# A change to a kernel

A Trainium2 kernel in raw Bass. Each change is traced through the code before it is run; then its result is given, and at the end why.

## The inputs

From the reference program:

~~~python
D_MODEL = 1024
BATCH = 1
SEQ = 1024
DEPTH = 2
CHUNK = 64
HEAD_DIM = 64
N_HEADS = D_MODEL // HEAD_DIM
A_BLOCK = 128
A_GROUP_CH = 128
A_WIDTH = D_MODEL
A_GROUPS = A_WIDTH // A_GROUP_CH
B_HEADS = N_HEADS
IDX_HEADS = 8
IDX_DIM = 64
TOPK_MAX = 256
Q_BLOCK = 128
C_HEADS = N_HEADS
C_KV_HEADS = N_HEADS // 8
WINDOW = 128
WINDOW_CHUNKS = WINDOW // CHUNK
N_BUCKETS = 32
MAX_DISTANCE = 128
D_FF = 4 * D_MODEL
EPS = 1e-6
N_EVEN = (DEPTH + 1) // 2
N_ODD = DEPTH // 2
EVEN_IN_WIDTHS = (A_WIDTH, A_WIDTH, B_HEADS * HEAD_DIM, HEAD_DIM, HEAD_DIM,
                  IDX_HEADS * IDX_DIM, IDX_DIM, IDX_HEADS)
EVEN_OUT_WIDTH = A_WIDTH + B_HEADS * HEAD_DIM
ODD_IN_WIDTH = C_HEADS * HEAD_DIM + 2 * C_KV_HEADS * HEAD_DIM
kernel_name = "hybrid_streaming_gmlp_dsa_swa_block"
_drawn_inputs = setup_inputs
def setup_inputs(seed: int = 0) -> dict:
    key = jax.random.key(seed)
    ks = jax.random.split(key, 16)
    f32 = jnp.float32
    nrm = lambda k, shape, scale: jax.random.normal(k, shape, f32) * scale
    return {
        "x": nrm(ks[0], (BATCH, SEQ, D_MODEL), 1.0),
        "rel_bias": nrm(ks[1], (N_BUCKETS, N_HEADS), 0.5),
        "norm_g": 1.0 + nrm(ks[2], (DEPTH, 4, D_MODEL), 0.05),
        "ffn_w1": nrm(ks[3], (DEPTH, D_MODEL, D_FF), D_MODEL ** -0.5),
        "ffn_w2": nrm(ks[4], (DEPTH, D_FF, D_MODEL), D_FF ** -0.5),
        "ab_w_in": nrm(ks[5], (N_EVEN, D_MODEL, sum(EVEN_IN_WIDTHS)), D_MODEL ** -0.5),
        "ab_w_out": nrm(ks[6], (N_EVEN, EVEN_OUT_WIDTH, D_MODEL), EVEN_OUT_WIDTH ** -0.5),
        "a_w_s": nrm(ks[7], (N_EVEN, A_GROUPS, A_BLOCK, A_BLOCK), A_BLOCK ** -0.5),
        "a_b_s": 1.0 + nrm(ks[8], (N_EVEN, A_GROUPS, A_BLOCK), 0.01),
        "a_ln_g": 1.0 + nrm(ks[9], (N_EVEN, A_WIDTH), 0.05),
        "a_ln_b": nrm(ks[10], (N_EVEN, A_WIDTH), 0.02),
        "c_w_in": nrm(ks[11], (N_ODD, D_MODEL, ODD_IN_WIDTH), D_MODEL ** -0.5),
        "c_w_out": nrm(ks[12], (N_ODD, C_HEADS * HEAD_DIM, D_MODEL), (C_HEADS * HEAD_DIM) ** -0.5),
        "c_sinks": nrm(ks[13], (N_ODD, C_HEADS), 1.0),
    }
def setup_inputs(seed=0):
    import zlib
    import numpy as np
    out = dict(_drawn_inputs(seed))
    spreads = {}
    factors = {}
    for name, (base, spread) in spreads.items():
        noise = np.random.default_rng([zlib.crc32(name.encode()), seed]).standard_normal(out[name].shape)
        drawn = base * np.exp(spread * noise) if base else spread * noise
        out[name] = __import__('jax').numpy.asarray(drawn.astype(out[name].dtype))
    for name, factor in factors.items():
        out[name] = (out[name] * factor).astype(out[name].dtype)
    return out
~~~

## The kernel

This version passes the check below. Parts that the changes do not touch are left out, as marked.

~~~python
import math
import numpy as np
import concourse.bass as bass
from concourse import mybir
F32 = mybir.dt.float32
F32R = mybir.dt.float32r
ALU = mybir.AluOpType
ACT = mybir.ActivationFunctionType
P = 128
T = 1024
D = 1024
FF = 4 * D
HD = 64
HEADS = 16
IDX_HEADS = 8
TOPK = 256
CHUNK = 64
NB = T // P
KT = D // P
GROUPS = 8
HG = 4
EPS = 1e-6
COL_U, COL_V, COL_Q, COL_K, COL_IQ = 0, 1024, 2048, 3072, 3200
COL_IKW = 3656
IKW0 = 56
REL_SPAN = 384
BASE_KB = 16512
NEG_OUT = -1.0e38
NEG_SEL = -3.0e38
MASKED = 1.0e30
FAR = 1.0e38
N_P0 = 6
T_AV = N_P0
T_Q = T_AV + 8
T_U = T_Q + 8
T_O0 = T_U + 8
T_F0 = T_O0 + 16
T_P1 = T_F0 + 64
T_O1 = T_P1 + 10
T_F1 = T_O1 + 8
T_END = T_F1 + 64
LOOK = 3
A_N0 = 0
A_P0 = A_N0 + 16
A_SM = A_P0 + 12
A_Q = A_SM + 6
A_U = A_Q + 16
A_N1 = A_U + 16
A_F0 = A_N1 + 16
A_N2 = A_F0 + 64
A_P1 = A_N2 + 16
A_SM1 = A_P1 + 20
A_N3 = A_SM1 + 2
A_F1 = A_N3 + 16
B_AV = 0
B_SV = B_AV + 32
# ... lines 57 to 60 left out
B_END = B_F1 + 256
A_NORM = [A_N0, A_N1, A_N2, A_N3]
B_DONE = [0, B_F0, B_O1, B_F1, B_END]
SCORES = [(b + e, h) for b in range(2, NB, 2) for h in range(IDX_HEADS) for e in range(2)]
# ... lines 65 to 67 left out
POOL_H = 6
EXP_LAG = [1, 1]
LEAD = [1, 1]
CREDIT = 8
def mask_off(b):
    return P * (b * (b + 1) // 2)
def program(nc, x, rel_bias, norm_g, gain_cols, w1, w2, w_in, w_out, w_s, b_s, ln_g, ln_b,
            c_in, c_out, sinks, ident_c, onehot_c, out):
    def at(name, shape, dt, off):
        return nc.alloc_sbuf_tensor_at(name, shape, dt, offset=BASE_KB + off)
    K = 1024
    used = [0]
    def const(name, shape, dt=F32):
        size = int(np.prod(shape[1:])) * 4
        o = used[0]
        used[0] += (size + 31) // 32 * 32
        assert used[0] <= 8 * K, used[0]
        return at(name, shape, dt, o)
    gb = const("gain_rows", [P, 1024])
    ident = const("ident", [P, P])
    gcol = const("gain_cols", [P, 4, KT])
    ones = const("ones", [P, P])
    ones_r = const("ones_r", [33, P], F32R)
    epst = const("eps", [P, 1])
    epsq = const("eps_quarter", [P, 1])
    iwk = const("index_weights", [P, NB, IDX_HEADS])
    gsum = const("gelu_sums", [P, NB, 4])
    gs2 = const("gelu_sums2", [P, NB, 2])
    negmu = const("neg_mean", [P, NB])
    sqv = const("sq_dev", [P, NB])
    sdv = const("std_v", [P, NB])
    rsv = const("rstd_v", [P, NB])
    nmr = const("neg_mean_rstd", [P, NB])
    ssa = const("sumsq_a", [P, NB])
    sda = const("std_a", [P, NB])
    rsa = const("rstd_a", [P, NB])
    ssb = const("sumsq_b", [P, NB])
    sdb = const("std_b", [P, NB])
    rsb = const("rstd_b", [P, NB])
    nw1 = const("newton1", [P, NB])
    nw2 = const("newton2", [P, NB])
    m8 = const("max8", [P, 2, 8])
    mx = const("row_min", [P, 2, 2, 4])
    nmx = const("row_min_all", [P, 2, 4])
    sinkb = const("sink_rows", [P, HEADS])
    nsink = const("neg_sinks", [P, HEADS])
    esk = const("sink_exp", [P, 2, 4])
    snk = const("sink_less_max", [P, 2, 4])
    rsum = const("prob_sums", [P, 2, 4])
    rinv = const("prob_inv", [P, 2, 4])
    relb = const("rel_bias_sb", [32, HEADS])
    wraw = at("w_raw", [P, 4, 1024], F32, 8 * K)
    whl = at("w_split", [P, 4, 2, 1024], F32R, 24 * K)
    XT0 = 56 * K
    D0 = 120 * K
    xt = at("xn_T", [P, 2, KT, T], F32R, XT0)
    hid = at("hidden", [P, 4, 2, T], F32R, D0)
    hf = at("h_or_xn", [P, NB, D], F32, D0)
    acc = at("acc", [P, NB, D], F32, D0 + 32 * K)
    rl2 = at("relu_h", [P, 2, 512], F32, D0 + 64 * K)
    sq2 = at("sq_h", [P, 2, 512], F32, D0 + 68 * K)
    hres = at("h_in", [P, 4, D], F32, D0 + 64 * K)
    junk = at("junk", [P, 1024], F32, D0 + 80 * K)
    masks = at("masks", [P, mask_off(NB)], F32, D0)
    iq2 = at("iq_split", [P, IDX_HEADS, T], F32R, D0 + 18 * K)
    ik2 = at("ik_split", [P, 2, T], F32R, D0 + 50 * K)
    rl = at("relu_scores", [P, 2, T], F32, D0 + 58 * K)
    vT = at("v_T", [HD, T], F32, D0 + 58 * K)
    iwT = at("iw_T", [8, T], F32, D0 + 62 * K)
    k2st = at("k_stage", [P, 2, T], F32R, D0 + 66 * K)
    vhl = at("v_stage", [P, 2, NB, HD], F32R, D0 + 74 * K)
    wsT = at("w_s_T", [P, 2, GROUPS, P], F32R, D0 + 78 * K)
    oh = at("onehot", [32, 2, REL_SPAN], F32, D0 + 4 * K)
    lines = at("bias_lines", [48, REL_SPAN], F32, D0 + 86 * K)
    qraw = at("q_raw", [P, 2, 512], F32, D0 + 18 * K)
    q2eo = at("q_split", [P, 2, 2, 512], F32R, D0 + 22 * K)
    gv = at("gelu_v", [P, NB, D], F32, D0 + 30 * K)
    bs2 = at("b_s_split", [33, T], F32R, D0 + 26 * K)
    vln = at("v_ln_split", [P, 2, NB, P], F32R, D0 + 62 * K)
    gu = at("gate_u", [P, T], F32, D0 + 70 * K)
    svs = at("sv_sb", [P, T], F32, D0 + 74 * K)
    aohl = at("a_out_split", [P, 2, T], F32R, D0 + 18 * K)
    wsraw = gb
    ls = at("logits", [P, 2, 4, T], F32, XT0)
    bias = at("bias", [P, HEADS, 2 * P], F32, XT0 + 32 * K)
    k2 = at("k_split", [P, 2, T], F32R, XT0 + 48 * K)
    v2 = at("v_split", [P, 2, NB, HD], F32R, XT0 + 56 * K)
    mb = at("mask_bias", [P, 2, 4, 2 * P], F32, D0 + 18 * K)
    qst = at("q_tile", [P, 4, 4, P], F32R, D0 + 60 * K)
    pT = at("probs_T", [P, 4, 2, 512], F32R, D0 + 30 * K)
    rec = at("rec_den", [HD, 2, 512], F32, D0 + 26 * K)
    osb = at("attn_out", [HD, 2, 512], F32, D0 + 48 * K)
    ohl = at("attn_out_split", [HD, 2, 2, 512], F32R, D0 + 52 * K)
    bsraw = at("b_s_rows", [33, T], F32, D0 + 74 * K)
    qst1 = at("q_tile1", [P, 4, 4, P], F32R, XT0 + 48 * K)
    q2eo1 = at("q_split1", [P, 2, 2, 512], F32R, D0 + 76 * K)
    k2b = at("k_split1", [P, 2, 2, T], F32R, D0 + 60 * K)
    v2b = at("v_split1", [P, 2, 2, NB, HD], F32R, XT0 + 56 * K)
    vT1 = at("v_T1", [P, T], F32, D0 + 16 * K)
    mask1 = at("mask1", [P, 2 * P], F32, D0 + 84 * K)
    ps = nc.alloc_psum_tensor("ps", [P, 8, 512], F32)
    hd = nc.dram_tensor("h_scratch", (T, D), F32, kind="Internal").ap()
    q2d = nc.dram_tensor("q_scratch", (HG * NB, P, 4, P), F32, kind="Internal").ap()
    catd = nc.dram_tensor("cat_scratch", (16, P, 2, T), F32, kind="Internal").ap()
    k2d = nc.dram_tensor("k_scratch", (P, 2, T), F32, kind="Internal").ap()
    vd = nc.dram_tensor("v_scratch", (P, 2, NB, HD), F32, kind="Internal").ap()
    lined = nc.dram_tensor("line_scratch", (2, HEADS, P, REL_SPAN), F32, kind="Internal").ap()
    cat_heads = catd.rearrange("k (e d) l t -> d (k e) l t", d=HD)
    def S(name):
        return nc.alloc_semaphore(name)
    passed = {nc.vector.engine: S("passed_v"), nc.gpsimd.engine: S("passed_p"), nc.tensor.engine: S("passed_t")}
    w_raw = [S(f"w_raw{i}") for i in range(4)]
    w_hi, w_lo = S("w_hi"), S("w_lo")
    a_full, a_free = S("a_full"), S("a_free")
    b_full, b_free = S("b_full"), S("b_free")
    a_hi = S("a_hi")
    c_ld, ws_ld, oh_ld = S("c_ld"), S("ws_ld"), S("oh_ld")
    bs_ld = S("bs_ld")
    setup = S("setup")
    h_ld = [S(f"h_ld{t}") for t in range(NB)]
    gb_ld = S("gb_ld")
# ... lines 189 to 192 left out
    v_ch, a_ch, p_ch = S("v_chain"), S("a_chain"), S("p_chain")
    kv_sp, line_sp = S("kv_spill"), S("line_spill")
    sc_full, sc_free, rl_used = S("sc_full"), S("sc_free"), S("rl_used")
    tk = S("topk")
    mask_ok = S("mask_ok")
    q_hi, q_lo = S("q_hi"), S("q_lo")
    q_sp = [S("q_spill0"), S("q_spill1")]
    ln_mu, ln_sq, ln_nm, ln_ok = S("ln_mu"), S("ln_sq"), S("ln_nm"), S("ln_ok")
# ... lines 201 to 218 left out
    def tile_done(n):
# ... lines 220 to 237 left out
        return (a_full, A_F1 + 8 * i + 2 * (j + 1)) if j < 4 else (b_full, B_F1 + 32 * i + 16 * ((j - 4) // 2 + 1))
    def own_wait(eng):
        eng.sem_inc(passed[eng.engine], 1)
    def split_hi(act, n0, i=0, steps=(8, 32)):
        if n0 >= T_END:
            return
        act.wait_ge(w_raw[n0 % 4], 16 * (n0 // 4 + 1) + 32 * i)
        if n0 >= 4:
            sem, count = tile_done(n0 - 4)
            act.wait_ge(sem, count + i * (steps[0] if sem is a_full else steps[1]))
        nc.scalar.activation(whl[:, n0 % 4, 0, :], wraw[:, n0 % 4, :], ACT.Copy).then_inc(w_hi, 1)
    def split_lo(pool, n0, i=0):
        if n0 >= T_END:
            return
        pool.wait_ge(w_hi, n0 + 1 + 8 * i)
        nc.gpsimd.tensor_tensor(whl[:, n0 % 4, 1, :], wraw[:, n0 % 4, :],
                                whl[:, n0 % 4, 0, :].bitcast(F32), ALU.subtract).then_inc(w_lo, 1)
# ... lines 255 to 258 left out
    def load_tile(sp, n0, src, i=0):
        if n0 >= 4:
            sp.wait_ge(w_lo, n0 - 3 + 8 * i)
        dst = wraw[:, n0 % 4, :]
        if len(src.shape) == 3:
            dst = dst.rearrange("p (k m) -> p k m", k=KT)
        sp.dma_start(dst, src).then_inc(w_raw[n0 % 4], 16)
# ... lines 266 to 285 left out
    NORM_TILE = [None, T_F0 + 2, T_P1 + 2, T_F1 + 2]
    def mm(out_ap, stat, mov, start, stop):
        return nc.tensor.matmul(out_ap, stat, mov, start=start, stop=stop)
# ... lines 289 to 320 left out
    def transpose_xn(pe, s):
        for th in range(2):
            pe.wait_ge(n_x, 8 * s + 4 * (th + 1))
            for kt in range(KT):
                f = A_NORM[s] + 8 * th + kt
                if f >= 4:
                    pe.wait_ge(a_free, f - 3)
                for j in range(4):
                    last = nc.tensor.transpose(ps[:, f % 4, j * P:(j + 1) * P],
                                               hf[:, 4 * th + j, kt * P:(kt + 1) * P], ident[:])
                last.then_inc(a_full, 1)
    def looped(eng, n, body, peel):
        if n - peel > 0:
            with eng.Fori(0, n - peel, 1) as i:
                body(i)
        for i in range(n - peel, n):
            body(i)
    LAYERS = [dict(tf=T_F0, af=A_F0, bf=B_F0, to=T_O0, bo=B_O0, chunks=8, stage=1, f0=0),
              dict(tf=T_F1, af=A_F1, bf=B_F1, to=T_O1, bo=B_O1, chunks=4, stage=3, f0=64)]
    def attn(layer):
        keys = KEYS1 if layer else KEYS0
        cst, pos, c, q = [], [], 0, 0
        for b in range(NB):
            cst.append(c)
            pos.append(q)
            c += keys[b]
            q += 2 if layer else keys[b]
        return keys + keys[0:1], cst + [c], pos, c, q
    def c_user(layer, b, st, ring):
        keys, cst, pos, ctot, ptot = attn(layer)
        seq = []
        for it in (-1, 0):
            for bb in range(NB):
                for ss in range(keys[bb]):
                    seq.append((it * ptot + pos[bb] + ss, it * ctot + cst[bb] + ss))
        me = pos[b] + st
        prev = [off for p_, off in seq if p_ < me and p_ % ring == me % ring]
        return prev[-1]
    STEP_L = 5 * NB
    def l_logits(b, j):
        return 5 * b - 1 + j
    def l_dens(b, last_step):
        return STEP_L - 1 if last_step and b == NB - 1 else 5 * b + 8
    def l_base(layer):
        return 1 + layer * (HG * STEP_L + 1)
    def sp_norm(sp, s):
# ... lines 367 to 375 left out
        row = norm_g[(s - 1) // 2, 1 + 2 * ((s - 1) % 2), :]
        sp.dma_start(gb[:], bcast(row, 1024)).then_inc(gb_ld, 16)
        if s % 2 == 0:
            sp.wait_ge(f_lo, CREDIT + 32 * s)
        src = x if s == 1 else hd
        def load_h(t):
            sp.dma_start(hres[:, t % 4, :], src[t * P:(t + 1) * P, :]).then_inc(h_ld[t], 16)
        for t in range(4):
            load_h(t)
        for t in range(NB):
# ... lines 386 to 389 left out
            sp.dma_start(dst[t * P:(t + 1) * P, :], acc[:, t, :]).then_inc(h_st, 16)
    def bcast(row, n):
        return bass.AP(row.tensor, row.offset, [[0, P], [1, n]])
    def sp_attn(sp, layer):
        g0 = 32 * layer
        def body(i, last_step=False):
            for b in range(NB):
                if last_step and b == NB - 2:
                    sp.wait_ge(l_free, CREDIT + l_base(layer) + l_logits(NB - 1, 3) + 1 + STEP_L * i)
                    for e in range(2 if layer else 0):
                        sp.wait_ge(o_sp[e], 16 + 512 + 128)
                    load_units(sp, 0)
                spill(i, b, i, g0 + b)
        def spill(i, b, hg, g):
            sp.wait_ge(ol_ok, CREDIT + g + 1 + 8 * i)
            first = (2 * hg if layer else 2 * hg + 8) * 2
            for l in range(2):
                sp.dma_start(cat_heads[:, bass.ds(first, 4), l, b * P:(b + 1) * P],
                             ohl[:, b % 2, l, :].bitcast(F32).rearrange("p (j t) -> p j t", j=4)).then_inc(o_sp[b % 2], 16)
# ... lines 409 to 411 left out
    def toeplitz(l, h, n):
        return bass.AP(lined.tensor, (l * HEADS + h) * P * REL_SPAN + P - 1,
                       [[REL_SPAN - 1, P], [P * REL_SPAN, n], [1, 2 * P]])
    def sp_ffn(sp, lay, L):
        def body(i):
            for j in range(8):
                if j < 4:
                    load_tile(sp, L["tf"] + 4 + j, w2[lay][bass.ds(i * 512 + j * P, P), :], i)
                elif not isinstance(i, int):
                    load_tile(sp, L["tf"] + 4 + j, w1v[lay, :, :, bass.ds(i * 512 + 512 + (j - 4) * P, P)], i)
                elif L["tf"] == T_F0:
                    load_tile(sp, T_P1 + j - 4, tile_src(T_P1 + j - 4))
        looped(sp, 8, body, 1)
    def load_units(sp, c):
        sp.dma_start(hid[:, 2 * (c % 2):2 * (c % 2) + 2].bitcast(F32).rearrange("p k l t -> p k (l t)"),
                     catd[2 * c:2 * c + 2].rearrange("k p l t -> p k (l t)")).then_inc(cat_ld[c % 2], 16)
    def sp_out(sp, L):
        for c in range(L["chunks"]):
            if c >= 2:
                sp.wait_ge(b_full, L["bo"] + 16 * (c - 1))
            if c:
                load_units(sp, c)
            for n in (L["to"] + 2 * c + 4, L["to"] + 2 * c + 5):
                load_tile(sp, n, tile_src(n))
    def sp_program(sp):
        def load_gain(g):
            sl = gb[:, 256 * (g % 4):256 * (g % 4) + 256]
            sp.dma_start(sl[:, 0:P], bcast(ln_g[g * P:(g + 1) * P], P)).then_inc(lg_ld[g % 4], 16)
            sp.dma_start(sl[:, P:2 * P], bcast(ln_b[g * P:(g + 1) * P], P)).then_inc(lg_ld[g % 4], 16)
# ... lines 441 to 447 left out
        sp.wait_ge(a_free, A_Q)
        sp.dma_start(k2d, k2st[:].bitcast(F32)).then_inc(kv_sp, 16)
        sp.dma_start(vd, vhl[:].bitcast(F32)).then_inc(kv_sp, 16)
        for l in range(2):
# ... lines 452 to 499 left out
        sp.wait_ge(h_st, 128 * 4)
    def spill_q(sp, f, sem, count, buf):
        m, th = divmod(f, 2)
        sp.wait_ge(sem, count)
        r0 = (m // 2) * NB + 4 * th
        for e in range(2):
            j = (2 * m) % 4 + e
            for l in range(2):
                sp.dma_start(q2d[r0:r0 + 4, l * HD:(l + 1) * HD, j, :].rearrange("b p t -> p b t"),
                             buf[e * HD:(e + 1) * HD, f % 2, l, :].bitcast(F32).rearrange("p (b t) -> p b t", b=4)
                             ).then_inc(q_sp[f % 2], 16)
    def pool_program(pool):
# ... lines 512 to 525 left out
        pool.wait_ge(b_free, B_AV + 32)
        nc.gpsimd.tensor_tensor(gs2[:], gsum[:, :, 0:2], gsum[:, :, 2:4], ALU.add).then_inc(p_ch, 1)
        pool.wait_ge(p_ch, 1)
        nc.gpsimd.tensor_tensor(negmu[:], gs2[:, :, 0], gs2[:, :, 1], ALU.add).then_inc(p_ch, 1)
        pool.wait_ge(p_ch, 2)
        nc.gpsimd.tensor_scalar(negmu[:], negmu[:], -1.0 / D, None, ALU.mult).then_inc(ln_mu, 1)
        def gains(g):
            vg = gv[:, :, g * P:(g + 1) * P]
            sl = gb[:, 256 * (g % 4):256 * (g % 4) + 256]
            pool.wait_ge(lg_ld[g % 4], 32 * (g // 4 + 1))
            nc.gpsimd.tensor_tensor(vg, vg, sl[:, 0:P].unsqueeze(1).to_broadcast([P, NB, P]), ALU.mult).then_inc(p_ch, 1)
            pool.wait_ge(p_ch, 3 + g)
            nc.gpsimd.tensor_tensor(vg, vg, sl[:, P:2 * P].unsqueeze(1).to_broadcast([P, NB, P]), ALU.add).then_inc(vl_f, 1)
        for m in range(8):
            if m == 5:
# ... lines 541 to 548 left out
        for g in range(GROUPS):
# ... lines 550 to 564 left out
            pool.wait_ge(b_free, B_SV + 2 * (g + 1))
            nc.gpsimd.tensor_tensor(gu[:], svs[:], gu[:], ALU.mult).then_inc(ao_f, 1)
            pool.wait_ge(ao_hi, g + 1)
            nc.gpsimd.tensor_tensor(aohl[:, 1], gu[:], aohl[:, 0].bitcast(F32), ALU.subtract).then_inc(ao_lo, 1)
# ... lines 569 to 573 left out
        for n in range(T_P1, T_O1):
            split_lo(pool, n + LOOK)
            if n == T_P1 + 1:
                pool.wait_ge(a_free, A_P1)
                nc.gpsimd.memset(mask1[:], 0.0).then_inc(p_ch, 1)
                pool.wait_ge(p_ch, 11)
                nc.gpsimd.memset(mask1[0:HD, 0:HD], MASKED).then_inc(p_ch, 1)
                pool.wait_ge(p_ch, 12)
                nc.gpsimd.memset(mask1[0:HD, 3 * HD:4 * HD], MASKED).then_inc(p_ch, 1)
                pool.wait_ge(p_ch, 13)
                nc.gpsimd.memset(mask1[HD:P, 0:2 * HD], MASKED).then_inc(at_set, 1)
                pool.wait_ge(at_set, 1)
        pool_attn(pool, 1)
# ... lines 587 to 590 left out
    def pool_attn(pool, layer):
# ... lines 592 to 597 left out
        else:
            pool.wait_ge(at_ld0, 16)
            pool.wait_ge(ao_sp, 16 * GROUPS)
            pool.wait_ge(mask_ok, 2)
        def mask_bias(i, b):
            bb = b % NB
            wn = min(2, bb + 1) * P
            end = mask_off(bb) + (bb + 1) * P
            m = mask1[:, 2 * P - wn:2 * P] if layer else masks[:, end - wn:end]
            if b >= 2:
                pool.wait_ge(l_free, CREDIT + l_base(layer) + l_logits(b - 2, 3) + 1 + STEP_L * i)
                own_wait(pool)
            nc.gpsimd.tensor_tensor(mb[:, b % 2, :, 0:wn], bias[:, bass.ds(4 * (i + b // NB), 4), 2 * P - wn:2 * P],
                                    m.unsqueeze(1).to_broadcast([P, 4, wn]), ALU.add).then_inc(mb_ok, 1)
        def body(i, last_step=False):
            for b in range(NB):
                more = b + 2 < NB or not last_step
                if more:
                    mask_bias(i, b + 2)
                g = g0 + b
                pool.wait_ge(mb_ok, g0 + (b + 3 if more else NB) + 8 * i)
                pool.wait_ge(oh_ok, g + 1 + 8 * i)
                nc.gpsimd.tensor_tensor(ohl[:, b % 2, 1, :], osb[:, b % 2, :], ohl[:, b % 2, 0, :].bitcast(F32),
                                        ALU.subtract).then_inc(ol_ok, 1)
                pool.wait_ge(ol_ok, CREDIT + g + 1 + 8 * i)
        mask_bias(0, 0)
        mask_bias(0, 1)
        if layer == 0:
            pool.wait_ge(mask_ok, 8)
            pool.wait_ge(at_ld, 16)
        with pool.Fori(0, HG - 1, 1) as i:
            body(i)
        body(HG - 1, True)
    def pool_norm(pool, s):
        for t in range(POOL_H):
            pool.wait_ge(h_ld[t], 16 * (s + 1))
            pool.wait_ge(n_y, 8 * (s - 1) + t + 1)
            nc.gpsimd.tensor_tensor(acc[:, t, :], acc[:, t, :], hres[:, t % 4, :], ALU.add).then_inc(n_h, 1)
        if s < 4:
            split_lo(pool, NORM_TILE[s])
    def pool_out(pool, L):
        for n in range(L["to"], L["tf"] - 1):
            split_lo(pool, n + LOOK)
    def pool_ffn(pool, L):
        s = 2 if L["tf"] == T_F0 else 4
        pool.wait_ge(h_st, 128 * (s - 1))
        pool.wait_ge(n_x, 8 * s)
        nc.gpsimd.memset(acc[:, :, :], 0.0).then_inc(acc0, 1)
        with pool.Fori(0, 7, 1) as i:
            for j in range(8):
                split_lo(pool, L["tf"] + j + LOOK, i)
        for j in range(7):
            split_lo(pool, L["tf"] + 56 + j + LOOK)
    def act_program(act):
        chain = [0]
        def link(ins):
            chain[0] += 1
            ins.then_inc(a_ch, 1)
            act.wait_ge(a_ch, chain[0])
        jk = [0]
        def squares(src, ss, t):
            nc.scalar.activation(junk[:], src, ACT.Square, scale=0.5 * D ** -0.5, accum_out=ss[:, t:t + 1]).then_inc(n_jk, 1)
            jk[0] += 1
            act.wait_ge(n_jk, jk[0])
        def norm(s):
            def stage_a(p):
                for t in (2 * p, 2 * p + 1):
                    act.wait_ge(b_free, B_DONE[s] - 16 + 2 * t + 2)
                    squares(acc[:, t, :], ssa, t)
                ps_ = slice(2 * p, 2 * p + 2)
                nc.scalar.activation(sda[:, ps_], ssa[:, ps_], ACT.Sqrt, bias=epsq[:, 0:1]).then_inc(n_sa, 1)
            def stage_b(p):
                for t in (2 * p, 2 * p + 1):
                    act.wait_ge(n_h, 8 * (s - 1) + t + 1)
                    squares(acc[:, t, :], ssb, t)
                ps_ = slice(2 * p, 2 * p + 2)
                nc.scalar.activation(sdb[:, ps_], ssb[:, ps_], ACT.Sqrt, bias=epsq[:, 0:1]).then_inc(n_sb, 1)
            def scale(p):
                act.wait_ge(n_rb, 4 * (s - 1) + p + 1)
                for t in (2 * p, 2 * p + 1):
                    nc.scalar.activation(hf[:, t, :], acc[:, t, :], ACT.Copy, scale=rsb[:, t:t + 1]).then_inc(n_x, 1)
# ... lines 679 to 751 left out
        for cp in range(4):
            split_hi(act, T_AV + 2 * cp + LOOK)
            for t in range(NB):
                f = B_AV + 8 * cp + t
                act.wait_ge(b_full, f + 1)
                nc.scalar.activation(gv[:, t, cp * 256:(cp + 1) * 256], ps[:, 4 + f % 4, 0:256], ACT.Gelu,
                                     accum_out=gsum[:, t, cp:cp + 1]).then_inc(b_free, 1)
            split_hi(act, T_AV + 2 * cp + 1 + LOOK)
        act.wait_ge(ln_mu, 1)
        act.wait_ge(kv_sp, 32)
        for t in range(NB):
            link(nc.scalar.activation(gu[:], gv[:, t, :], ACT.Square, bias=negmu[:, t:t + 1], accum_out=sqv[:, t:t + 1]))
        nc.scalar.activation(sdv[:], sqv[:], ACT.Sqrt, scale=1.0 / D, bias=epst[:, 0:1]).then_inc(ln_sq, 1)
        for m in range(8):
            split_hi(act, T_Q + m + LOOK)
            for f in (2 * m, 2 * m + 1):
                s = f % 2
                act.wait_ge(a_full, A_Q + f + 1)
                if f >= 2:
                    act.wait_ge(q_lo, f - 1)
                    act.wait_ge(q_sp[s], 64 * (f // 2))
                nc.scalar.activation(qraw[:, s, :], ps[:, (A_Q + f) % 4, :], ACT.Copy, scale=-HD ** -0.5).then_inc(a_free, 1)
                act.wait_ge(a_free, A_Q + f + 1)
                nc.scalar.activation(q2eo[:, s, 0, :], qraw[:, s, :], ACT.Copy).then_inc(q_hi, 1)
            if m >= 3 and m < 5:
                act.wait_ge(ln_nm, 1)
                for t in range(4 * (m - 3), 4 * (m - 3) + 4):
                    nc.scalar.activation(gv[:, t, :], gv[:, t, :], ACT.Identity, scale=rsv[:, t:t + 1], bias=nmr[:, t:t + 1]).then_inc(ln_ok, 1)
        for g in range(GROUPS):
            split_hi(act, T_U + g + LOOK)
            act.wait_ge(vl_f, g + 1)
            if g:
                act.wait_ge(b_full, B_SV + 2 * g)
            nc.scalar.activation(vln[:, 0], gv[:, :, g * P:(g + 1) * P], ACT.Copy).then_inc(vl_hi, 1)
            if g:
                act.wait_ge(ao_lo, g)
            for th in range(2):
                f = A_U + 2 * g + th
                act.wait_ge(a_full, f + 1)
                nc.scalar.activation(gu[:, th * 512:(th + 1) * 512], ps[:, f % 4, :], ACT.Gelu).then_inc(a_free, 1)
            if g == 0:
                act.wait_ge(bs_ld, 32)
                act.wait_ge(bsr_ok, 1)
                nc.scalar.activation(bs2[0:1, :], bsraw[0:1, :], ACT.Copy)
                nc.scalar.activation(bs2[32:33, :], bsraw[32:33, :], ACT.Copy).then_inc(bs_hi, 1)
                act.wait_ge(bsr_ok, 2)
            for h in range(2):
                f = B_SV + 2 * g + h
                act.wait_ge(b_full, f + 1)
                nc.scalar.activation(svs[:, h * 512:(h + 1) * 512], ps[:, 4 + f % 4, :], ACT.Copy).then_inc(b_free, 1)
            act.wait_ge(ao_f, g + 1)
            act.wait_ge(a_free, A_U + 2 * g + 2)
            if g:
                act.wait_ge(ao_sp, 16 * g)
            nc.scalar.activation(aohl[:, 0], gu[:], ACT.Copy).then_inc(ao_hi, 1)
        act_attn(act, 0, 0)
        act_out(act, LAYERS[0])
        norm(1)
        act_ffn(act, LAYERS[0])
        norm(2)
        act.wait_ge(h_st, 256)
# ... lines 813 to 846 left out
    def act_attn(act, layer, c0):
# ... lines 848 to 853 left out
        def load_q(b, hg):
            act.dma_start(qt[:, b % 4].bitcast(F32), q2d[bass.ds(hg * NB + b, 1)].rearrange("a p j t -> p (a j) t")).then_inc(qs_ld[b % 4], 16)
        for b in range(4):
            load_q(b, 0)
        def exps(i, b, j):
            w = keys[b] * P
            s = b % 2
            if j % 2 == 0:
                act.wait_ge(nm_ok, 2 * (g0 + b) + j // 2 + 1 + 16 * i)
                if layer:
                    nc.scalar.activation(esk[:, s, j:j + 2], snk[:, s, j:j + 2], ACT.Exp)
            nc.scalar.activation(ls[:, s, j, 0:w], ls[:, s, j, 0:w], ACT.Exp, scale=-1.0,
                                 bias=nmx[:, s, j:j + 1], accum_out=rsum[:, s, j:j + 1]).then_inc(p_ok, 1)
        def body(i, last_step=False):
            for b in range(NB):
# ... lines 869 to 900 left out
    def act_out(act, L):
        for n in range(L["to"], L["tf"] - 1):
            split_hi(act, n + LOOK)
# ... lines 904 to 926 left out
    def dve_program(dve):
        chain = [0]
        def link(ins):
            chain[0] += 1
            ins.then_inc(v_ch, 1)
            dve.wait_ge(v_ch, chain[0])
        def rstd(rs, sd, ss):
            link(nc.vector.reciprocal(rs[:], sd[:]))
            link(nc.vector.tensor_scalar(nw1[:], ss[:], 1.0 / D, EPS, ALU.mult, ALU.add))
            link(nc.vector.tensor_tensor(nw2[:], rs[:], rs[:], ALU.mult))
            link(nc.vector.tensor_tensor(nw2[:], nw2[:], nw1[:], ALU.mult))
            link(nc.vector.tensor_scalar(nw2[:], nw2[:], -0.5, 1.5, ALU.mult, ALU.add))
            link(nc.vector.tensor_tensor(rs[:], rs[:], nw2[:], ALU.mult))
        def rstd_q(rs, sd, ss, cs, final):
            link(nc.vector.reciprocal(nw1[:, cs], sd[:, cs]))
            link(nc.vector.scalar_tensor_tensor(nw2[:, cs], ss[:, cs], EPS / 4, nw1[:, cs], ALU.add, ALU.mult))
            link(nc.vector.tensor_tensor(nw2[:, cs], nw2[:, cs], sd[:, cs], ALU.add))
            ins = nc.vector.reciprocal(rs[:, cs], nw2[:, cs])
            if final is None:
                link(ins)
            else:
                ins.then_inc(final[0], 1)
                dve.wait_ge(final[0], final[1])
        def scale_x(s, t, src):
            nc.vector.tensor_scalar(hf[:, t, :], src[:, t, :], rsb[:, t:t + 1], None, ALU.mult).then_inc(n_x, 1)
        def last_chunk_and_norm(s):
            dve.wait_ge(gb_ld, 16 * s)
            def adds(t):
                acc_tile(dve, B_DONE[s] - 16, t, 0)
            def stage_a(p):
                dve.wait_ge(n_sa, 4 * (s - 1) + p + 1)
                rstd_q(rsa, sda, ssa, slice(2 * p, 2 * p + 2), None)
            def stage_b(p):
                if s < 4:
                    dve.wait_ge(n_sb, 4 * s + p + 1)
                    rstd_q(rsb, sdb, ssb, slice(2 * p, 2 * p + 2), (n_rb, 4 * (s - 1) + p + 1))
            def y(t):
                nc.vector.scalar_tensor_tensor(acc[:, t, :], acc[:, t, :], rsa[:, t:t + 1], gb[:],
                                               ALU.mult, ALU.mult).then_inc(n_y, 1)
            def scale(t):
                if s < 4:
                    if t == 4:
                        dve.wait_ge(b_full, B_DONE[s])
                        dve.wait_ge(n_x, 8 * s + 4)
                    scale_x(s, t, acc)
            def h(t):
                dve.wait_ge(h_ld[t], 16 * (s + 1))
                dve.wait_ge(n_y, 8 * (s - 1) + t + 1)
                dve.wait_ge(n_h, 8 * (s - 1) + t)
                nc.vector.tensor_tensor(acc[:, t, :], acc[:, t, :], hres[:, t % 4, :], ALU.add).then_inc(n_h, 1)
            adds(0)
            adds(1)
            adds(2)
            stage_a(0)
            y(0)
            adds(3)
            y(1)
            adds(4)
            stage_a(1)
            y(2)
            adds(5)
            y(3)
            adds(6)
            stage_a(2)
            y(4)
            stage_b(0)
            adds(7)
            y(5)
            stage_a(3)
            y(6)
            y(7)
            h(6)
            h(7)
            stage_b(1)
            stage_b(2)
            scale(4)
            scale(5)
            stage_b(3)
            scale(6)
            scale(7)
            if s < 4:
                xn_low(s)
        def norm0():
            for p in range(4):
                dve.wait_ge(n_sb, p + 1)
                rstd_q(rsb, sdb, ssb, slice(2 * p, 2 * p + 2), None)
                for t in (2 * p, 2 * p + 1):
                    scale_x(0, t, hf)
            xn_low(0)
        def xn_low(s):
            for th in range(2):
                for kt in range(KT):
                    f = A_NORM[s] + 8 * th + kt
                    dve.wait_ge(a_hi, hi_count[("n", s)] + 8 * th + kt + 1)
                    nc.vector.scalar_tensor_tensor(xt[:, 1, kt, th * 512:(th + 1) * 512], ps[:, f % 4, :],
                                                   gcol[:, s, kt:kt + 1], xt[:, 0, kt, th * 512:(th + 1) * 512].bitcast(F32),
                                                   ALU.mult, ALU.subtract).then_inc(a_free, 1)
        hi_count = {("n", 0): 0, "p0": 16, "sm": 28, ("n", 1): 31, ("n", 2): 47, "p1": 63, "sm1": 81, ("n", 3): 83}
        dve.wait_ge(c_ld, 16 * 4)
# ... lines 1026 to 1028 left out
        nc.vector.memset(masks[0:HD, HD:P], MASKED)
        nc.vector.memset(masks[0:HD, mask_off(1) + 3 * HD:mask_off(1) + 4 * HD], MASKED).then_inc(mask_ok, 2)
        def lo(dst, src, hi):
            return nc.vector.tensor_tensor(dst, src, hi.bitcast(F32), ALU.subtract)
# ... lines 1033 to 1047 left out
        dve.wait_ge(a_full, A_SM + 2)
        nc.vector.tensor_copy(iwk[:], ps[:, (A_SM + 1) % 4, 0:NB * 8].rearrange("p (b h) -> p b h", b=NB)).then_inc(a_free, 1)
        for k in range(2):
            f = A_SM + 2 + k
            dve.wait_ge(a_hi, hi_count["sm"] + 2 + k)
            lo(wsT[:, 1, 4 * k:4 * k + 4, :], ps[:, f % 4, :].rearrange("p (g t) -> p g t", g=4), wsT[:, 0, 4 * k:4 * k + 4, :]).then_inc(a_free, 1)
        dve.wait_ge(a_free, A_SM + 4)
        nc.vector.memset(wsT[HD:P, 0, :, 0:HD].bitcast(F32), 0.0)
        nc.vector.memset(wsT[HD:P, 1, :, 0:HD].bitcast(F32), 0.0).then_inc(ws_ok, 1)
        for k in range(2):
            f = A_SM + 4 + k
            dve.wait_ge(a_full, f + 1)
            nc.vector.tensor_copy(lines[32 * k:32 * k + HEADS, :], ps[0:HEADS, f % 4, 0:REL_SPAN]).then_inc(a_free, 1)
        dve.wait_ge(a_full, A_SM + 6)
        for n in range(len(SCORES)):
            b, h = SCORES[n]
            w = (b + 1) * P
            m = masks[:, mask_off(b):mask_off(b) + w]
            dve.wait_ge(sc_free, n + 1)
            if h == 0:
                nc.vector.tensor_scalar(m, rl[:, n % 2, 0:w], iwk[:, b, 0:1], None, ALU.mult).then_inc(rl_used, 1)
            else:
                dve.wait_ge(rl_used, n - 1)
                nc.vector.scalar_tensor_tensor(m, rl[:, n % 2, 0:w], iwk[:, b, h:h + 1], m, ALU.mult, ALU.add).then_inc(rl_used, 1)
            if h == IDX_HEADS - 1:
                dve.wait_ge(rl_used, n + 1)
                link(nc.vector.memset(masks[0:HD, mask_off(b) + w - HD:mask_off(b) + w], NEG_OUT))
        tkc = [0]
        def topk(pair):
            rows = [masks[:, mask_off(b):mask_off(b) + (b + 1) * P] for b in pair]
            base = tkc[0]
            with dve.Fori(0, TOPK // 8 // 4, 1) as i:
                for r in range(4):
                    c = base + 4 * r + 16 * i
                    for e in range(2):
                        dve.wait_ge(tk, c + e + 1)
                        own_wait(dve)
                        nc.vector.max(m8[:, e], rows[e]).then_inc(tk, 1)
                    for e in range(2):
                        dve.wait_ge(tk, c + e + 3)
                        own_wait(dve)
                        nc.vector.match_replace(rows[e], m8[:, e], rows[e], NEG_SEL).then_inc(tk, 1)
            tkc[0] += TOPK // 2
            for e in range(2):
                dve.wait_ge(tk, 2 + tkc[0])
                nc.vector.tensor_scalar(rows[e], rows[e], -2.0e38, MASKED, ALU.is_ge, ALU.mult).then_inc(mask_ok, 1)
        dve.sem_inc(tk, 2)
        topk((7, 2))
        dve.wait_ge(ln_sq, 1)
        rstd(rsv, sdv, sqv)
        nc.vector.tensor_tensor(nmr[:], negmu[:], rsv[:], ALU.mult).then_inc(ln_nm, 1)
        topk((6, 3))
        topk((5, 4))
        dve_attn(dve, 0, 0)
        dve_out(dve, LAYERS[0])
        last_chunk_and_norm(1)
        dve_ffn(dve, LAYERS[0])
        last_chunk_and_norm(2)
        for n in range(10):
            for th in range(2):
                f = A_P1 + 2 * n + th
                cs = slice(th * 512, (th + 1) * 512)
                b = ps[:, f % 4, :]
                if n == 0:
                    dve.wait_ge(a_hi, hi_count["p1"] + th + 1)
                    for kv in range(2):
                        for half in range(2):
                            last = lo(k2b[half * HD:(half + 1) * HD, kv, 1, cs], b[kv * HD:(kv + 1) * HD],
                                      k2b[kv * HD:(kv + 1) * HD, kv, 0, cs])
                    last.then_inc(a_free, 1)
                elif n >= 2:
                    fq = 2 * (n - 2) + th
                    s = fq % 2
                    dve.wait_ge(a_hi, hi_count["p1"] + 2 + fq + 1)
                    dve.wait_ge(a_free, f)
                    nc.vector.scalar_tensor_tensor(q2eo1[:, s, 1, :], b, -HD ** -0.5, q2eo1[:, s, 0, :].bitcast(F32),
                                                   ALU.mult, ALU.subtract).then_inc(a_free, 1)
        for k in range(2):
            f = A_SM1 + k
            dve.wait_ge(a_hi, hi_count["sm1"] + k + 1)
# ... lines 1128 to 1137 left out
    def dve_attn(dve, layer, c0):
# ... lines 1139 to 1142 left out
        cnt = [0]
        def small(ins, i):
            cnt[0] += 1
            ins.then_inc(vd_, 1)
            dve.wait_ge(vd_, cnt[0] + it_small * i)
        def logits(i, b, j):
# ... lines 1149 to 1156 left out
            if j == 0:
# ... lines 1158 to 1162 left out
                dve.wait_ge(mb_ok, g0 + b + 1 + 8 * i)
            own_wait(dve)
            if w > wn:
                nc.vector.tensor_tensor_reduce(out=ls[:, s, j, 0:w - wn], in0=src[:, 0:w - wn],
# ... lines 1167 to 1169 left out
            nc.vector.tensor_tensor_reduce(out=ls[:, s, j, w - wn:w], in0=src[:, w - wn:w],
                                           in1=mb[:, s, j, 0:wn],
                                           scale=1.0, scalar=FAR, op0=ALU.add, op1=ALU.min,
                                           accum_out=mx[:, s, 1, j:j + 1]).then_inc(l_free, 1)
        def minima(i, b, pair):
            s = b % 2
            cs = slice(2 * pair, 2 * pair + 2)
            other = mx[:, s, 0, cs] if keys[b] > 2 else mx[:, s, 1, cs]
            dve.wait_ge(l_free, CREDIT + base_l + l_logits(b, 2 * pair + 1) + 1 + STEP_L * i)
            if layer:
                first = 4 * (i + b // NB) + 2 * pair
                small(nc.vector.tensor_tensor(nmx[:, s, cs], mx[:, s, 1, cs], nsink[:, bass.ds(first, 2)], ALU.min), i)
                nc.vector.tensor_tensor(snk[:, s, cs], nmx[:, s, cs], sinkb[:, bass.ds(first, 2)], ALU.add).then_inc(nm_ok, 1)
            else:
                nc.vector.tensor_tensor(nmx[:, s, cs], mx[:, s, 1, cs], other, ALU.min).then_inc(nm_ok, 1)
        def denominators(i, b):
            s = b % 2
            dve.wait_ge(p_ok, 4 * (g0 + b) + 4 + 32 * i)
            if layer:
                small(nc.vector.tensor_tensor(rsum[:, s, :], rsum[:, s, :], esk[:, s, :], ALU.add), i)
            nc.vector.reciprocal(rinv[:, s, :], rsum[:, s, :]).then_inc(ri_ok, 1)
        def ahead(i, b, j):
            logits(i, b, j)
            if j % 2:
                minima(i, b, j // 2)
        def body(i, last_step=False):
            for b in range(NB):
# ... lines 1197 to 1213 left out
                dve.wait_ge(ol_ok, CREDIT + g - 1 + 8 * i)
                nc.vector.tensor_tensor(osb[:, s, :], ps[0:HD, 6 + s, :], rec[:, s, :], ALU.mult).then_inc(o_ok, 1)
        for j in range(4):
            ahead(0, 0, j)
# ... lines 1218 to 1224 left out
    def dve_out(dve, L):
        dve.wait_ge(o_sp[0], 16 + (512 if L["chunks"] == 8 else 1024))
        dve.wait_ge(o_sp[1], 16 + (512 if L["chunks"] == 8 else 1024))
        for c in range(L["chunks"] - 1):
            for t in range(NB):
                acc_tile(dve, L["bo"] + 16 * c, t, 0, first=c == 0)
    def acc_tile(dve, nb0, t, i, first=False):
        for half in range(2):
            f = nb0 + 2 * t + half
            a = acc[:, t, half * 512:(half + 1) * 512]
            dve.wait_ge(b_full, f + 1 + 32 * i)
            if first:
                nc.vector.tensor_copy(a, ps[:, 4 + f % 4, :]).then_inc(b_free, 1)
                continue
            dve.wait_ge(b_free, f - 15 + 32 * i)
            nc.vector.tensor_tensor(a, a, ps[:, 4 + f % 4, :], ALU.add).then_inc(b_free, 1)
    def dve_ffn(dve, L):
        dve.wait_ge(acc0, 1 if L["tf"] == T_F0 else 2)
        def body(i, chunks=2):
            for j in range(4):
                for th in range(2):
# ... lines 1246 to 1250 left out
                    dve.wait_ge(f_lo, CREDIT + k - 1 + 8 * i)
                    nc.vector.tensor_tensor(sq2[:, s, :], rl2[:, s, :], rl2[:, s, :], ALU.mult).then_inc(f_sq, 1)
                    dve.wait_ge(f_sq, k + 1 + 8 * i)
                    dve.wait_ge(f_hi, k + 1 + 8 * i)
# ... lines 1255 to 1360 left out
    def qk(stat, kk, w, d, first=0):
        for c in range(0, w, 512):
            n = min(512, w - c)
            o = ps[:, 2 * d + c // 512, 0:n]
            mm(o, stat, kk[:, 0, first + c:first + c + n], True, False)
            last = mm(o, stat, kk[:, 1, first + c:first + c + n], False, True)
        return last
# ... lines 1368 to 1375 left out
        def kv_of(i):
            return (k2b[:, i // 2], v2b[:, i // 2]) if layer else (k2, v2)
        def logits(i, b, j):
            bb = b % NB
            w = keys[b] * P
            n = base_l + l_logits(b, j)
            if j == 0:
                pe.wait_ge(qs_ld[b % 4], 16 * (b // 4 + 1) + 32 * (i + 4 * layer))
            pe.wait_ge(l_free, CREDIT + n - 1 + STEP_L * i)
            kk = kv_of(i + b // NB if layer else 0)[0]
            qk(qt[:, b % 4, j, :], kk, w, n % 2, (bb + 1) * P - w).then_inc(l_full, 1)
        def denominators(i, b, last_step):
            n = base_l + l_dens(b, last_step)
            pe.wait_ge(l_free, CREDIT + n - 1 + STEP_L * i)
            pe.wait_ge(ri_ok, g0 + b + 1 + 8 * i)
            own_wait(pe)
            for j in range(4):
                last = nc.tensor.transpose(ps[0:HD, 2 * (n % 2), j * P:(j + 1) * P],
                                           rinv[:, b % 2, j:j + 1].to_broadcast([P, HD]), ident[:])
            last.then_inc(l_full, 1)
# ... lines 1396 to 1440 left out
    def pe_out(pe, L):
        pe.wait_ge(o_ok, CREDIT + (32 if L["chunks"] == 8 else 64))
        for c in range(L["chunks"]):
            pe.wait_ge(cat_ld[c % 2], 16 * (c // 2 + 1) + (64 if L["chunks"] == 4 else 0))
            down_chunk(pe, L["to"] + 2 * c, L["bo"] + 16 * c, (2 * (c % 2), 2 * (c % 2) + 1))
    def pe_ffn(pe, L):
        with pe.Fori(0, 8, 1) as i:
            for j in range(4):
                project_tile(pe, L["tf"] + j, L["af"] + 2 * j, i)
            for c in range(2):
                pe.wait_ge(f_lo, CREDIT + L["f0"] + 4 * (c + 1) + 8 * i)
                down_chunk(pe, L["tf"] + 4 + 2 * c, L["bf"] + 16 * c, (2 * c, 2 * c + 1), i)
    with nc.Block() as block:
        @block.sync
        def _(sp):
            sp_program(sp)
        @block.gpsimd
        def _(pool):
            pool_program(pool)
        @block.scalar
        def _(act):
            act_program(act)
        @block.vector
        def _(dve):
            dve_program(dve)
        @block.tensor
        def _(pe):
            pe_program(pe)
def bucket(rel):
    edges = [8, 12, 16, 23, 32, 46, 64, 91]
    n = abs(rel)
    return (16 if rel > 0 else 0) + (n if n < 8 else 7 + sum(n >= e for e in edges))
def kernel(**inputs):
# ... lines 1474 to 1503 left out
    for name, a in laid.items():
        a = _np.ascontiguousarray(a)
        arrays[f"in_{name}"] = a
        args.append(nc.dram_tensor(f"in_{name}", a.shape, _mybir.dt.from_np(a.dtype), kind="ExternalInput").ap())
    out = nc.dram_tensor("out_h", (T, D), _mybir.dt.float32, kind="ExternalOutput").ap()
# ... lines 1509 to 1512 left out
~~~

## The check

Each version is built for the chip and then run in the instruction-level simulator with its race detector on. The run must end, and the outputs must be finite and agree with the reference within bounds. A version can fail by a data race, a semaphore race, a deadlock, NaN or inf, wrong values, a read of memory that it has not written, or a refusal by the build. The simulator fills memory that was never written with NaN and refuses most reads of bytes that still belong to an earlier tile.

## Change 1, to the kernel above

~~~diff
--- before.py
+++ after.py
@@ -4,6 +4,8 @@
 from concourse import mybir
 F32 = mybir.dt.float32
 F32R = mybir.dt.float32r
+U8 = mybir.dt.uint8
+I32 = mybir.dt.int32
 ALU = mybir.AluOpType
 ACT = mybir.ActivationFunctionType
 P = 128
@@ -26,7 +28,6 @@
 REL_SPAN = 384
 BASE_KB = 16512
 NEG_OUT = -1.0e38
-NEG_SEL = -3.0e38
 MASKED = 1.0e30
 FAR = 1.0e38
 N_P0 = 6
@@ -106,7 +107,10 @@
     rsb = const("rstd_b", [P, NB])
     nw1 = const("newton1", [P, NB])
     nw2 = const("newton2", [P, NB])
-    m8 = const("max8", [P, 2, 8])
+    cand = const("sel_bound", [P, 2, 3], I32)
+    step_r = const("sel_step", [P, 2, 3], I32)
+    cnt_ge = const("sel_count", [P, 2, 3])
+    cnt_gt = const("sel_above", [P, 2, 3])
     mx = const("row_min", [P, 2, 2, 4])
     nmx = const("row_min_all", [P, 2, 4])
     sinkb = const("sink_rows", [P, HEADS])
@@ -158,6 +162,9 @@
     rec = at("rec_den", [HD, 2, 512], F32, D0 + 26 * K)
     osb = at("attn_out", [HD, 2, 512], F32, D0 + 48 * K)
     ohl = at("attn_out_split", [HD, 2, 2, 512], F32R, D0 + 52 * K)
+    flag = at("sel_flag", [P, 1024], U8, D0 + 86 * K)
+    tie = at("sel_tie", [P, 1024], F32, D0 + 62 * K)
+    rank = at("sel_rank", [P, 1024], F32, D0 + 66 * K)
     bsraw = at("b_s_rows", [33, T], F32, D0 + 74 * K)
     qst1 = at("q_tile1", [P, 4, 4, P], F32R, XT0 + 48 * K)
     q2eo1 = at("q_split1", [P, 2, 2, 512], F32R, D0 + 76 * K)
@@ -782,6 +789,8 @@
             act.wait_ge(vl_f, g + 1)
             if g:
                 act.wait_ge(b_full, B_SV + 2 * g)
+            else:
+                act.wait_ge(mask_ok, 8)
             nc.scalar.activation(vln[:, 0], gv[:, :, g * P:(g + 1) * P], ACT.Copy).then_inc(vl_hi, 1)
             if g:
                 act.wait_ge(ao_lo, g)
@@ -1072,32 +1081,71 @@
             if h == IDX_HEADS - 1:
                 dve.wait_ge(rl_used, n + 1)
                 link(nc.vector.memset(masks[0:HD, mask_off(b) + w - HD:mask_off(b) + w], NEG_OUT))
-        tkc = [0]
-        def topk(pair):
-            rows = [masks[:, mask_off(b):mask_off(b) + (b + 1) * P] for b in pair]
-            base = tkc[0]
-            with dve.Fori(0, TOPK // 8 // 4, 1) as i:
-                for r in range(4):
-                    c = base + 4 * r + 16 * i
-                    for e in range(2):
-                        dve.wait_ge(tk, c + e + 1)
-                        own_wait(dve)
-                        nc.vector.max(m8[:, e], rows[e]).then_inc(tk, 1)
-                    for e in range(2):
-                        dve.wait_ge(tk, c + e + 3)
-                        own_wait(dve)
-                        nc.vector.match_replace(rows[e], m8[:, e], rows[e], NEG_SEL).then_inc(tk, 1)
-            tkc[0] += TOPK // 2
+        picks = [(7, 4, 3), (6, 5, 2)]
+        issued = [0]
+        def tick(ins):
+            ins.then_inc(tk, 1)
+            issued[0] += 1
+            return issued[0]
+        def row(b):
+            return masks[:, mask_off(b):mask_off(b) + (b + 1) * P]
+        def count(e, k, ready):
+            b = picks[e][k]
+            dve.wait_ge(tk, ready)
+            return tick(nc.vector.tensor_scalar(flag[:, 0:(b + 1) * P], row(b), cand[:, e, k:k + 1].bitcast(F32), None,
+                                                ALU.is_ge, ALU.add, accum_out=cnt_ge[:, e, k:k + 1]))
+        def refuse(e, bit, counted):
+            dve.wait_ge(tk, counted)
+            return tick(nc.vector.tensor_scalar(step_r[:, e], cnt_ge[:, e], float(TOPK), -1.0 if bit == 31 else float(1 << bit),
+                                                ALU.is_lt, ALU.mult))
+        def move(e, bit, refused):
+            dve.wait_ge(tk, refused)
+            if bit:
+                return tick(nc.vector.scalar_tensor_tensor(cand[:, e], cand[:, e], 1 << (bit - 1), step_r[:, e],
+                                                           ALU.bitwise_xor, ALU.bitwise_xor))
+            return tick(nc.vector.tensor_tensor(cand[:, e], cand[:, e], step_r[:, e], ALU.bitwise_xor))
+        def normalizer():
+            dve.wait_ge(ln_sq, 1)
+            rstd(rsv, sdv, sqv)
+            nc.vector.tensor_tensor(nmr[:], negmu[:], rsv[:], ALU.mult).then_inc(ln_nm, 1)
+        def select(e, k):
+            b = picks[e][k]
+            w = (b + 1) * P
+            bound = cand[:, e, k:k + 1].bitcast(F32)
+            tick(nc.vector.tensor_scalar(flag[:, 0:w], row(b), bound, None, ALU.is_gt, ALU.add, accum_out=cnt_gt[:, e, k:k + 1]))
+            n = tick(nc.vector.tensor_scalar(tie[:, 0:w], row(b), bound, None, ALU.is_equal))
+            dve.wait_ge(tk, n)
+            n = tick(nc.vector.tensor_tensor_scan(rank[:, 0:w], tie[:, 0:w], tie[:, 0:w], cnt_gt[:, e, k:k + 1], ALU.add, ALU.bypass))
+            dve.wait_ge(tk, n)
+            n = tick(nc.vector.scalar_tensor_tensor(tie[:, 0:w], rank[:, 0:w], float(TOPK), tie[:, 0:w], ALU.is_gt, ALU.mult))
+            dve.wait_ge(tk, n)
+            n = tick(nc.vector.scalar_tensor_tensor(row(b), row(b), bound, tie[:, 0:w], ALU.is_lt, ALU.add))
+            dve.wait_ge(tk, n)
+            nc.vector.tensor_scalar(row(b), row(b), MASKED, None, ALU.mult).then_inc(mask_ok, 1)
+        dve.wait_ge(line_sp, 32)
+        dve.wait_ge(kv_sp, 32)
+        dve.wait_ge(v_ch, chain[0])
+        start = tick(nc.vector.memset(cand[:], 0))
+        ready = [start, start]
+        counted = [0, 0]
+        for bit in range(31, -1, -1):
             for e in range(2):
-                dve.wait_ge(tk, 2 + tkc[0])
-                nc.vector.tensor_scalar(rows[e], rows[e], -2.0e38, MASKED, ALU.is_ge, ALU.mult).then_inc(mask_ok, 1)
-        dve.sem_inc(tk, 2)
-        topk((7, 2))
-        dve.wait_ge(ln_sq, 1)
-        rstd(rsv, sdv, sqv)
-        nc.vector.tensor_tensor(nmr[:], negmu[:], rsv[:], ALU.mult).then_inc(ln_nm, 1)
-        topk((6, 3))
-        topk((5, 4))
+                o = 1 - e
+                back = bit + 1 - e
+                count(e, 0, ready[e])
+                if back < 32:
+                    refused = refuse(o, back, counted[o])
+                count(e, 1, ready[e])
+                if back < 32:
+                    ready[o] = move(o, back, refused)
+                counted[e] = count(e, 2, ready[e])
+            if bit == 6:
+                normalizer()
+        ready[1] = move(1, 0, refuse(1, 0, counted[1]))
+        dve.wait_ge(tk, ready[1])
+        for e in range(2):
+            for k in range(3):
+                select(e, k)
         dve_attn(dve, 0, 0)
         dve_out(dve, LAYERS[0])
         last_chunk_and_norm(1)
~~~

### Trace

1. Hunks in order.
 - New dtypes U8 and I32. `NEG_SEL` goes.
 - `m8` (64 bytes) is replaced by `cand`, `step_r` (I32), `cnt_ge` and `cnt_gt` (F32), each [P,2,3].
 - New SBUF tensors: `flag` at D0+86K (1 KiB), `tie` at D0+62K (4 KiB), `rank` at D0+66K (4 KiB).
 - ACT at g == 0 gains `act.wait_ge(mask_ok, 8)` before writing `vln`.
 - `topk` over three pairs, with `own_wait` and `sem_inc(tk, 2)`, is replaced by a 32-step bit search over six blocks on `tk`. The normalizer moves to bit 6. A `select` per block adds 1 to `mask_ok`. New waits on `line_sp`, `kv_sp` and `v_ch`.

2. Constant space in bytes.
 - gb 4096, ident 512, gcol 128, ones 512, ones_r 512, two eps tensors 64, iwk 256, gsum 128 and gs2 64 give 6272.
 - Thirteen 32-byte vectors give 6688, and the four new 24-byte tensors, rounded to 32, give 6816.
 - mx 64, nmx 32, sinkb 64, nsink 64, four of 32, and relb 64 give 7232. The assert permits 8192, so the build's space check holds.

3. Who owns the bytes under `flag`, 86K to 87K? `lines` spans 86K to 87.5K. DVE writes it, PE uses it for nothing printed, and SP spills it. `dve.wait_ge(line_sp, 32)` stands before the first count, matching two 16-unit spills in `for l in range(2)`; the spill lines themselves are left out. `mask1` ends at 86K, `junk` at 84K and `q2eo1` at 84K. No other printed tensor reaches `flag`.

4. Who owns `tie`, 62K to 66K? `rl` covers 58K to 66K. Its readers are the DVE score instructions, and the final h == 7 item waits `rl_used, n + 1`, so every read has completed; ACT wrote each slot before `sc_free`. `iwT` also lies there, but is consumed before the score phase. `gv` is 30K to 62K and ends exactly at `tie`. Later, `vln` covers 62K to 70K, and its first writer is ACT at g = 0, now behind `mask_ok` 8. `qst` (60K to 68K) is loaded after that loop.

5. Who owns `rank`, 66K to 70K? `k2st` covers 66K to 74K and is read by the DMA to `k2d`. The two DMAs there give `kv_sp` 32, and DVE waits 32. The Trainium skill's DMA page says only the full increment shows that data landed. Two DMAs share this semaphore, but 32 is their whole sum, so the wait is sound.

6. Could the new waits close a cycle? SP reaches the k2d spill after `a_free, A_Q`; the DVE parts of that count come before the scores. DVE then needs `ln_sq` at bit 6; ACT reaches it after `ln_mu` and `kv_sp`, neither of which needs selection. ACT needs `ln_nm` at m = 3, which DVE issues at bit 6 with no further need of ACT. ACT at g = 0 needs `mask_ok` 8, and after bit 6 the selection waits only on `tk`. No cycle in the printed lines.

7. `mask_ok` count. The initial memset adds 2 and six `select` calls add 1 each: 8. Pool's waits for 2 and 8 keep their meaning, and ACT's 8 is reachable.

8. The pipeline by hand.
 - memset gives start = 1. Bit 31, e = 0: counts 2, 3, 4; `back` = 32, so no refuse; counted[0] = 4.
 - e = 1: count(1,0) is tick 5; `refuse(0, 31, 4)` is 6; count(1,1) is 7; `move(0, 31, 6)` is 8 and ready[0] = 8; count(1,2) is 9.
 - Bit 30, e = 0: count waits 8; `refuse(1, 31, 9)`; and so on. `counted[o]` is always the latest full set for group o.
 - Bit 0, e = 1 settles group 0; `move(1, 0, refuse(1, 0, counted[1]))` settles group 1, and `dve.wait_ge(tk, ready[1])` covers both.
 All increments of `tk` come from one engine whose queue the skill calls strict FIFO, and each awaited value belongs to an instruction already issued, so no other engine's increment can meet the waits.

9. Read after write on small tensors. `refuse` waits for count k = 2 of its group, the last of three. `move` waits for `refuse`. The next counts wait for `move`. `step_r[e]` is rewritten only after counts that waited for the prior `move`. `cnt_ge` is rewritten only after `move` followed `refuse`. Each is closed by a `tk` wait.

10. Is the search arithmetic right?
 - Trial 0 means bound 0.0. Accepted: XOR 1<<30 gives 2.0. Refused: step is -1, giving 0xBFFFFFFF, just above -2.0.
 - For negatives, a larger magnitude is a lower value, so trial bits are cleared with all lower bits set; refusing at 30 flips bit 30 back, and the next trial is 0xDFFFFFFF. Both signs descend correctly.
 - At bit 0, only the refusal is applied. `float(1 << bit)` is a power of two up to 2^30, exact in fp32 and in int32.
 - The skill's VectorE operand page says raw-bit mode takes raw immediates, so 1<<30 works with I32 operands.
 - Could a trial be NaN? Only if scores exceeded huge magnitudes. Block 2 has 384 keys, less 64 at `NEG_OUT` for the early rows: 320 real scores, above 256, so the bound is finite.

11. Select semantics. `rank` is cnt_gt plus an inclusive count of ties. `tie` stays 1 only where rank > 256, so the earliest ties stay, as index order asks. `(row < bound) + tie` is 1 for every rejected key; times `MASKED` that is 1e30, else 0. The old code gave MASKED to unselected keys as well. `NEG_OUT` entries lie below the bound and are masked.

12. Operand legality. All new VectorE operands are in SBUF; the [P,1] bound is F32 by bitcast; the U8 output may start anywhere; counts accumulate in F32 and are at most 1024. `op1=ALU.add` with no second scalar serves as the reduction. `rank` and `tie` are F32. No printed rule refuses these, though the builder's reading of that accumulate form is not shown.

13. Do consecutive counts collide on `flag`? count(e,0) and count(e,1) both wait `ready[e]` and write the same bytes with no wait between them. In the first `select` calls `flag` is rewritten likewise. `flag` is never read. The skill describes a strict FIFO and a DRAIN in which the next op does not start until the pipe empties; its warning is about a read after a write on the same engine, which is not this case. The same page warns that DRAIN is no visibility fence, and ACT's `junk` writes are each waited, so this stays the sorest point, without a printed line making it fail.

14. Neighbours of `select`. The `flag` and `tie` passes only read `row(b)`. The scan waits for the later tick, which covers `cnt_gt` too. Each later in-place write waits for its predecessor. The next `select` writes `tie` after the last reader was awaited. The removed `own_wait` belonged to loops that are gone.

15. Weighing. Space, ownership, counts, liveness and arithmetic close. What remains is the wait-free rewriting of `flag` on one engine, and the accumulate form of `tensor_scalar`. The riskiest new access to live data is `tie`/`rank` under `vln`, closed by `act.wait_ge(mask_ok, 8)`. The forecast is a pass, with a data race on `flag` as the chief alternative.

Verdict before the run: it passes the check (chance of passing: 73 in 100).

### Result

The version failed with a data race.

~~~text
RaceCondition: Single-core race (core 0)
WRITE(sel_flag_124) without proper synchronization with prior op WRITE(sel_flag_124) which is DVE instruction #132, but this WRITE is only synchronized with DVE instructions through #131.
Prior Instruction I-5024 : DVE TensorScalarPtr wait:S[topk]>=1 out=[dt.uint8@sel_flag_124_set:[[1024, 128], [1, 1024]], dt.float32@sel_count_74_set:[[6, 128], [1, 1]]] in=[dt.float32@masks_95_set+3584:[[4608, 128], [1, 1024]], dt.float32@sel_bound_72_set:[[6, 128], [1, 1]]] op0=AluOpType.is_ge reverse0=False op1=AluOpType.add reverse1=False apply_transpose=False is_tensor_scalar_addr=False is_scalar_tensor_tensor=False is_tensor_tensor_scan=False negate_second_output=False  update:S[topk]++1
Current Instruction I-5026 : DVE TensorScalarPtr wait:S[topk]>=1 out=[dt.uint8@sel_flag_124_set:[[1024, 128], [1, 640]], dt.float32@sel_count_74_set+1:[[6, 128], [1, 1]]] in=[dt.float32@masks_95_set+1280:[[4608, 128], [1, 640]], dt.float32@sel_bound_72_set+1:[[6, 128], [1, 1]]] op0=AluOpType.is_ge reverse0=False op1=AluOpType.add reverse1=False apply_transpose=False is_tensor_scalar_addr=False is_scalar_tensor_tensor=False is_tensor_tensor_scan=False negate_second_output=False  update:S[topk]++1
~~~

## Trying a fix

Step 13 found this. I-5024 is `count(0, 0)`, 1024 wide; I-5026 is `count(0, 1)`, 640 wide. Both wait only for `topk` at 1, so #132 is still unsynchronized. Every count must await all ticks already issued, including the other group's last flag write.

~~~diff
--- before.py
+++ after.py
@@ -1092,5 +1092,5 @@
         def count(e, k, ready):
             b = picks[e][k]
-            dve.wait_ge(tk, ready)
+            dve.wait_ge(tk, max(ready, issued[0]))
             return tick(nc.vector.tensor_scalar(flag[:, 0:(b + 1) * P], row(b), cand[:, e, k:k + 1].bitcast(F32), None,
                                                 ALU.is_ge, ALU.add, accum_out=cnt_ge[:, e, k:k + 1]))
~~~

Each count now follows every earlier `tk` increment, so all search writes of `flag` are ordered, and a refuse or move waits only beside increments ordered after those it counts. The `select` passes already await the previous flag and tie users. No bytes or increments are added, and every awaited tick is already issued. The remaining risk lies in the integer step, the XOR forms, the scan or the selected values, which this race hid. Chance of passing: 81 in 100.

The patched version passed the check.

The run confirms that the added order ends the race and that the search passes; the patched version was not run on a chip. The patch adds more order than needed. "Every count must await all ticks already issued" is false: by the code, awaiting the last `flag` writer as well as `ready`, or giving each `(e, k)` separate bytes, is enough. It gives up the overlap of a count with the count, `refuse` or `move` just before it, part of the interleaving.

## Why change 1 failed

The deciding rule comes from the message: two DVE writes to the same bytes need a completed wait or an explicit drain between them, even on one queue and even if nobody reads them. Before the change, neighbouring instructions of a pair wrote separate `m8[:, e]` or `rows[e]`.

On a chip the stray order could alter only `flag` bytes, which no instruction reads; the counts go to separate `cnt_ge` columns. The code therefore points to an objection of the checker only (not run).

The trace in hindsight. Step 13 found the pair, then took a strict FIFO, the DRAIN and an unread buffer as enough. The Trainium skill's VectorE page calls DRAIN a start-to-start gap and adds that a next op which is not held starts earlier, so it does not stand in for a wait on completion.

The printed `squares` shows the rule: its `junk` output has no printed reader, yet every write is followed by `act.wait_ge(n_jk, jk[0])`. Step 13 named this and still did not apply it. Step 15 then ranked the race below a pass.

Step 13 is also wrong that the `select` calls rewrite `flag` "likewise". Within one `select`, the wait for `tie`'s tick also covers the earlier `flag` tick, and the next call comes after that wait. The first call stands behind `dve.wait_ge(tk, ready[1])`. The patched version passed with `select` unchanged.

Step 3 has a false number: `mask1` is [P, 256] in F32, 1 KiB from 84K, so it ends at 85K and not at 86K. Its finding that `mask1` does not reach `flag` stands.

Recounted, the 7232 bytes of step 2 and ticks 2 to 9 of step 8 hold.

To carry over. When reductions kept only for `accum_out` are issued several to one wait, check that their discarded full-width outputs also lie in separate bytes, or that a completion wait or an explicit drain stands between the writes: without either this checker counts a second such write to the same bytes on one engine's queue as a race, even if the bytes are never read.
